# A change to a kernel

A Trainium2 kernel in Tile for eight cores. Each change is traced through the code before it is run; then its result is given, and at the end why.

## The inputs

From the reference program:

~~~python
D_MODEL = 1024
BATCH = 1
SEQ = 512
DEPTH = 1
CHUNK = 64
LEFT_CHUNKS = 8
BAND = LEFT_CHUNKS + 1
N_HEADS = 16
HEAD_DIM = 64
D_ATTN = N_HEADS * HEAD_DIM
MAX_REL = 128
D_RNN = D_MODEL
N_RG_BLOCKS = 16
RG_BLOCK = D_RNN // N_RG_BLOCKS
CONV_W = 4
RG_C = 8.0
D_FF = ((8 * D_MODEL // 3 + 255) // 256) * 256
IN_COLS = 3 * D_ATTN + 2 * D_RNN + 2 * D_MODEL
EPS = 1e-6
NEG_INF = -1e30
kernel_name = "hybrid_chunked_attn_rglru_gated_block"
_drawn_inputs = setup_float32
def setup_float32(seed: int = 0) -> dict:
    key = jax.random.key(0)
    ks = jax.random.split(key, 20)
    L = DEPTH
    def nrm(k, shape, fan_in):
        return jax.random.normal(k, shape, jnp.float32) * (fan_in ** -0.5)
    x = jax.random.normal(ks[0], (BATCH, SEQ, D_MODEL), jnp.float32)
    norm_mix_g = 1.0 + 0.05 * jax.random.normal(ks[1], (L, D_MODEL), jnp.float32)
    w_in = nrm(ks[2], (L, D_MODEL, IN_COLS), D_MODEL)
    b_merge = 0.01 * jax.random.normal(ks[3], (L, 2 * D_MODEL), jnp.float32)
    rel_table = 0.5 * jax.random.normal(ks[4], (L, N_HEADS, 2 * MAX_REL + 1), jnp.float32)
    w_attn_out = nrm(ks[5], (L, D_ATTN, D_MODEL), D_ATTN)
    conv_w = nrm(ks[6], (L, CONV_W, D_RNN), CONV_W)
    conv_b = 0.01 * jax.random.normal(ks[7], (L, D_RNN), jnp.float32)
    w_rg_r = nrm(ks[8], (L, N_RG_BLOCKS, RG_BLOCK, RG_BLOCK), RG_BLOCK)
    b_rg_r = 0.01 * jax.random.normal(ks[9], (L, D_RNN), jnp.float32)
    w_rg_i = nrm(ks[10], (L, N_RG_BLOCKS, RG_BLOCK, RG_BLOCK), RG_BLOCK)
    b_rg_i = 0.01 * jax.random.normal(ks[11], (L, D_RNN), jnp.float32)
    u = jax.random.uniform(ks[12], (L, D_RNN), jnp.float32, 0.9, 0.999)
    a0 = u ** (1.0 / RG_C)
    rg_lambda = jnp.log(a0) - jnp.log1p(-a0)
    w_rnn_out = nrm(ks[13], (L, D_RNN, D_MODEL), D_RNN)
    w_o = nrm(ks[14], (L, D_MODEL, D_MODEL), D_MODEL)
    norm_ffn_g = 1.0 + 0.05 * jax.random.normal(ks[15], (L, D_MODEL), jnp.float32)
    w_ffn_in = nrm(ks[16], (L, D_MODEL, 2 * D_FF), D_MODEL)
    w_ffn_out = nrm(ks[17], (L, D_FF, D_MODEL), D_FF)
    final_norm_g = 1.0 + 0.05 * jax.random.normal(ks[18], (D_MODEL,), jnp.float32)
    return {"x": x, "norm_mix_g": norm_mix_g, "w_in": w_in, "b_merge": b_merge,
            "rel_table": rel_table, "w_attn_out": w_attn_out, "conv_w": conv_w,
            "conv_b": conv_b, "w_rg_r": w_rg_r, "b_rg_r": b_rg_r, "w_rg_i": w_rg_i,
            "b_rg_i": b_rg_i, "rg_lambda": rg_lambda, "w_rnn_out": w_rnn_out, "w_o": w_o,
            "norm_ffn_g": norm_ffn_g, "w_ffn_in": w_ffn_in, "w_ffn_out": w_ffn_out,
            "final_norm_g": final_norm_g}
def setup_float32(seed=0):
    import zlib
    import numpy as np
    out = dict(_drawn_inputs(seed))
    spreads = {}
    factors = {'norm_mix_g': 2.9,
     'b_merge': 25.827,
     'conv_b': 3.199,
     'b_rg_r': 38.212,
     'b_rg_i': 34.542,
     'norm_ffn_g': 4.39}
    for name, (base, spread) in spreads.items():
        noise = np.random.default_rng([zlib.crc32(name.encode()), seed]).standard_normal(out[name].shape)
        drawn = base * np.exp(spread * noise) if base else spread * noise
        out[name] = __import__('jax').numpy.asarray(drawn.astype(out[name].dtype))
    for name, factor in factors.items():
        out[name] = (out[name] * factor).astype(out[name].dtype)
    return out
def setup_inputs():
    return {k: jnp.asarray(v).astype(jnp.bfloat16) for k, v in setup_float32(0).items()}
~~~

## The kernel

This version passes the check below. Lines that stand in the diff are not repeated here, as marked.

~~~python
from concourse import mybir, bass
from concourse.masks import make_identity
AX = ("core_a", "core_b", "hbm")
def input_shard_spec():
    return {
        "rel_table": (None, AX, None),
        "w_attn_out": (None, None, AX),
# ... lines 8 to 14 stand in the diff
        "b_rg_i": (None, AX),
        "rg_lambda": (None, AX),
        "w_rg_r": (None, AX, None, None),
        "w_rg_i": (None, AX, None, None),
    }
def kernel(tc, ins, outs):
    nc = tc.nc
    bf = mybir.dt.bfloat16
    f32 = mybir.dt.float32
    ACT = mybir.ActivationFunctionType
    ALU = mybir.AluOpType
    AXX = mybir.AxisListType.X
    G = [list(range(8))]
    H = 2
    EPS = 1e-6
    out = outs[0][0]
    ds = bass.ds
    import contextlib
    es = contextlib.ExitStack()
    with es:
        sb = es.enter_context(tc.sbuf_pool(name="sb", bufs=1))
        wk = es.enter_context(tc.sbuf_pool(name="wk", bufs=2))
        dr = es.enter_context(tc.tile_pool(name="dr", bufs=1, space=bass.MemoryType.DRAM))
        ps = es.enter_context(tc.psum_pool(name="ps", bufs=1))
        def pmm(name, shape=None, dt=f32, tag="A", bufs=4):
            return ps.tile(shape or [128, 512], dt, name=name, tag=tag, bufs=bufs)
        def T(name, shape, dt=bf):
            return sb.tile(shape, dt, name=name)
        x_sb = T("x_sb", [128, 4, 1024])
        xown = T("xown", [128, 4, 128])
        w_seg = [T(f"w_seg{g}", [128, 8, 128]) for g in range(7)]
        w_ao = T("w_ao", [128, 8, 128])
        w_ro = T("w_ro", [128, 8, 128])
# ... lines 48 to 192 stand in the diff
                nc.tensor.matmul(p[:], w_seg[g][:, k, :], xnT[:, k, 256 * h:256 * h + 256], start=(k == 0), stop=(k == 7))
            return p
# ... lines 195 to 254 stand in the diff
                nk = 128 * (t + 1)
                po = pmm("po", [128, 128])
                for hd in range(2):
                    r = slice(64 * hd, 64 * hd + 64)
                    sc = pmm("sc", [128, 512], tag="S", bufs=2)
                    nc.tensor.matmul(sc[:, 0:nk], qT[r, 128 * t:128 * t + 128], kT[r, 0:nk], start=True, stop=True)
                    sn = wk.tile([128, 512], f32, name="sn")
                    nm = wk.tile([128, 1], f32, name="nm", bufs=4)
                    nc.vector.tensor_tensor_reduce(sn[:, 0:nk], sc[:, 0:nk], biasT[:, hd, 512 - nk:512], 1.0, 3.0e38, ALU.add, ALU.min, nm[:])
                    pe = wk.tile([128, 512], bf, name="pe", bufs=3)
                    rs = wk.tile([128, 1], f32, name="rs", bufs=4)
                    nc.scalar.activation(pe[:, 0:nk], sn[:, 0:nk], ACT.Exp, bias=nm[:], scale=-1.0, accum_out=rs[:])
                    nc.vector.reciprocal(rs[:], rs[:])
                    dg = wk.tile([128, 128], bf, name="dg", bufs=3)
                    nc.vector.tensor_scalar(dg[:], ident[:], rs[:], None, ALU.mult)
                    pT = pmm("pT", [128, 512])
                    for j in range(t + 1):
                        nc.tensor.matmul(pT[:, 128 * j:128 * j + 128], pe[:, 128 * j:128 * j + 128], dg[:], start=True, stop=True)
                    pb = wk.tile([128, 512], bf, name="pb", bufs=3)
                    if hd == 0:
                        nc.vector.tensor_copy(pb[:, 0:nk], pT[:, 0:nk])
                    else:
                        nc.scalar.activation(pb[:, 0:nk], pT[:, 0:nk], ACT.Identity)
# ... lines 278 to 286 stand in the diff
            inc = cc.remote_dma_broadcast_einops(dst, src, remote_sem=s, repeat=pat)
            cc.wait_inc(s, inc, acquire=[dst])
        def a2a(dst, src, pat):
            s = next(sem)
            inc = cc.remote_dma_broadcast_einops(dst, src, remote_sem=s, rearrange=pat)
            cc.wait_inc(s, inc, acquire=[dst])
# ... lines 293 to 344 stand in the diff
                nc.scalar.activation(sg[0:M], t1[0:M], ACT.Silu)
# ... lines 346 to 371 stand in the diff
            pst = pmm("pst", [128, 1])
            nc.tensor.matmul(pst[:], selq[:].rearrange("p a b -> p (a b)"), ss[:], start=True, stop=True)
            mt = wk.tile([128, 1], f32, name="mt")
            nc.vector.tensor_scalar(mt[:], pst[:], 1.0 / 1024, EPS, ALU.mult, ALU.add)
            rt = wk.tile([128, 1], f32, name="rt")
            nc.gpsimd.tensor_tensor(rt[:], mt[:], mhalf[:, 0:1], ALU.pow)
# ... lines 378 to 420 stand in the diff
~~~

## The check

Each version is built for the chip and then run in the instruction-level simulator with its race detector on. The run must end, and the outputs must be finite and agree with the reference within bounds. A version can fail by a data race, a semaphore race, a deadlock, NaN or inf, wrong values, a read of memory that it has not written, or a refusal by the build. The simulator fills memory that was never written with NaN and refuses most reads of bytes that still belong to an earlier tile. Tile gives a tile its slot at its first write; tiles of one tag take their slots in the order in which the code first writes them, while other ready work may be reordered; a deadlock over slots is found when the kernel is built.

## Change 1, to the kernel above

~~~diff
--- before.py
+++ after.py
@@ -8,7 +8,7 @@
         "w_rnn_out": (None, None, AX),
         "w_o": (None, None, AX),
         "w_ffn_out": (None, AX, None),
-        "b_merge": (None, None),
+        "norm_ffn_g": (None, AX),
         "conv_w": (None, None, AX),
         "conv_b": (None, AX),
         "b_rg_r": (None, AX),
@@ -48,145 +48,204 @@
         w_oo = T("w_oo", [128, 8, 128])
         w_fi = T("w_fi", [128, 8, 2, 352])
         w_fo = T("w_fo", [128, 3, 1024])
-        vecs = T("vecs", [26, 128])
+        veca = T("veca", [9, 128])
+        vecb = T("vecb", [10, 128])
         padt = T("padt", [2, 640])
         hank = T("hank", [128, 2, 512])
         biasT = T("biasT", [128, 2, 512], f32)
         rgw = T("rgw", [128, 2, 128])
         fg = T("fg", [128, 256])
-        orall = [T(f"orall{h}", [128, 8, 2, 256]) for h in range(H)]
+        oall = [T(f"oall{h}", [128, 8, 256]) for h in range(H)]
+        rall = [T(f"rall{h}", [128, 8, 256]) for h in range(H)]
+        hres = [T(f"hres{h}", [128, 8, 32]) for h in range(H)]
         mall = [T(f"mall{h}", [128, 8, 256]) for h in range(H)]
         hall = [T(f"hall{h}", [128, 8, 256]) for h in range(H)]
         ssall = [T(f"ssall{h}", [128, 8, 2], f32) for h in range(H)]
-        prec = [T(f"prec{h}", [128, 2, 1024]) for h in range(H)]
+        prec = [T(f"prec{h}_{t}", [128, 1024]) for h in range(H) for t in range(2)]
         fin = [T(f"fin{h}", [128, 8, 256]) for h in range(H)]
-        pid = nc.sync.partition_id()
-        pid_v = nc.vector.partition_id()
         x2d = ins["x"][0]
         win = ins["w_in"][0].rearrange("(k p) n -> p k n", p=128)
-        for t in range(4):
+        def ld_x(t):
             nc.sync.dma_start(out=x_sb[:, t, :], in_=x2d[t * 128:(t + 1) * 128, :])
-        nc.scalar.dma_start(out=vecs[0:8, :], in_=ins["norm_mix_g"][0].rearrange("(k p) -> k p", p=128))
+        ld_x(0)
+        ld_x(1)
+        nc.scalar.dma_start(out=veca[0:8, :], in_=ins["norm_mix_g"][0].rearrange("(k p) -> k p", p=128))
+        nc.scalar.dma_start(out=veca[8:9, :], in_=ins["rg_lambda"][:, :])
         nc.scalar.dma_start(out=padt[:, 0:257], in_=ins["rel_table"][0])
-        nc.scalar.dma_start(out=vecs[8:16, :], in_=ins["norm_ffn_g"][0].rearrange("(k p) -> k p", p=128))
-        nc.scalar.dma_start(out=vecs[16:20, :], in_=ins["conv_w"][0])
-        nc.scalar.dma_start(out=vecs[20:21, :], in_=ins["conv_b"][:, :])
-        nc.scalar.dma_start(out=vecs[21:22, :], in_=ins["b_rg_r"][:, :])
-        nc.scalar.dma_start(out=vecs[22:23, :], in_=ins["b_rg_i"][:, :])
-        nc.scalar.dma_start(out=vecs[23:24, :], in_=ins["rg_lambda"][:, :])
-        for g in (0, 1, 2, 3):
+        pid = nc.sync.partition_id()
+        def ld_w(g):
             nc.sync.dma_start(out=w_seg[g][:], in_=win[:, :, ds(pid * 128 + g * 1024, 128)])
+        ld_w(0)
+        ld_w(1)
+        ld_x(2)
+        ld_x(3)
+        ld_w(2)
+        nc.sync.dma_start(out=vecb[0:4, :], in_=ins["conv_w"][0])
+        ld_w(3)
+        nc.sync.dma_start(out=vecb[4:5, :], in_=ins["conv_b"][:, :])
+        nc.sync.dma_start(out=vecb[5:6, :], in_=ins["b_rg_r"][:, :])
+        ld_w(4)
+        nc.sync.dma_start(out=vecb[6:7, :], in_=ins["b_rg_i"][:, :])
         bm = ins["b_merge"].rearrange("o (s c) -> (o s) c", s=2)
-        nc.sync.dma_start(out=vecs[24:26, :], in_=bm[:, ds(pid * 128, 128)])
-        for g in (4, 5, 6):
-            nc.sync.dma_start(out=w_seg[g][:], in_=win[:, :, ds(pid * 128 + g * 1024, 128)])
+        nc.sync.dma_start(out=vecb[7:9, :], in_=bm[:, ds(pid * 128, 128)])
+        nc.sync.dma_start(out=vecb[9:10, :], in_=ins["norm_ffn_g"][:, :])
         nc.gpsimd.memset(rgw[:], 0.0)
         for i, nm in enumerate(("w_rg_r", "w_rg_i")):
             for b in range(2):
                 nc.sync.dma_start(out=rgw[64 * b:64 * b + 64, i, 64 * b:64 * b + 64], in_=ins[nm][0, b])
-        nc.sync.dma_start(out=w_ao[:], in_=ins["w_attn_out"][0].rearrange("(k p) n -> p k n", p=128))
-        nc.sync.dma_start(out=w_ro[:], in_=ins["w_rnn_out"][0].rearrange("(k p) n -> p k n", p=128))
-        nc.sync.dma_start(out=w_oo[:], in_=ins["w_o"][0].rearrange("(k p) n -> p k n", p=128))
-        nc.sync.dma_start(out=xown[:], in_=x2d.rearrange("(t p) n -> p t n", p=128)[:, :, ds(pid * 128, 128)])
-        wfi = ins["w_ffn_in"][0].rearrange("(k p) n -> p k n", p=128)
-        for g in range(2):
-            nc.sync.dma_start(out=w_fi[:, :, g, :], in_=wfi[:, :, ds(pid * 352 + g * 2816, 352)])
-        wfo = ins["w_ffn_out"][0]
-        nc.sync.dma_start(out=w_fo[:, 0:2, :], in_=wfo[0:256, :].rearrange("(k p) n -> p k n", p=128))
-        nc.sync.dma_start(out=w_fo[0:96, 2, :], in_=wfo[256:352, :])
-        fgd = ins["final_norm_g"].rearrange("(q f) -> q f", q=4)
-        for q in range(4):
-            nc.sync.dma_start(out=fg[32 * q:32 * q + 32, :], in_=fgd[q:q + 1, :].broadcast_to([32, 256]))
+        ld_w(5)
+        ld_w(6)
+        def ld_tail():
+            nc.sync.dma_start(out=w_ao[:], in_=ins["w_attn_out"][0].rearrange("(k p) n -> p k n", p=128))
+            nc.sync.dma_start(out=w_ro[:], in_=ins["w_rnn_out"][0].rearrange("(k p) n -> p k n", p=128))
+            nc.sync.dma_start(out=w_oo[:], in_=ins["w_o"][0].rearrange("(k p) n -> p k n", p=128))
+            nc.sync.dma_start(out=xown[:], in_=x2d.rearrange("(t p) n -> p t n", p=128)[:, :, ds(pid * 128, 128)])
+            wfi = ins["w_ffn_in"][0].rearrange("(k p) n -> p k n", p=128)
+            for g in range(2):
+                nc.sync.dma_start(out=w_fi[:, :, g, :], in_=wfi[:, :, ds(pid * 352 + g * 2816, 352)])
+            wfo = ins["w_ffn_out"][0]
+            nc.sync.dma_start(out=w_fo[:, 0:2, :], in_=wfo[0:256, :].rearrange("(k p) n -> p k n", p=128))
+            nc.sync.dma_start(out=w_fo[0:96, 2, :], in_=wfo[256:352, :])
+            fgd = ins["final_norm_g"].rearrange("(q f) -> q f", q=4)
+            for q in range(4):
+                nc.sync.dma_start(out=fg[32 * q:32 * q + 32, :], in_=fgd[q:q + 1, :].broadcast_to([32, 256]))
         ident = T("ident", [128, 128])
         make_identity(nc, ident[:])
         onesb = T("onesb", [128, 128])
         nc.gpsimd.memset(onesb[:], 1.0)
         mhalf = T("mhalf", [128, 2], f32)
         nc.gpsimd.memset(mhalf[:], -0.5)
-        sel16 = T("sel16", [128, 16], f32)
-        nc.vector.tensor_reduce(sel16[:], ident[:].rearrange("x (r p) -> x p r", p=16), op=ALU.add, axis=AXX)
-        selt = T("selt", [128, 2, 32])
-        nc.gpsimd.memset(selt[:], 0.0)
-        for t in range(2):
-            nc.vector.tensor_copy(selt[:, t, 16 * t:16 * t + 16], sel16[:])
-        sel32 = T("sel32", [128, 32], f32)
-        nc.vector.tensor_reduce(sel32[:], ident[:].rearrange("x (r p) -> x p r", p=32), op=ALU.add, axis=AXX)
-        selq = T("selq", [128, 4, 32], f32)
-        for q in range(4):
-            nc.vector.tensor_copy(selq[:, q, :], sel32[:])
-        pv_ = pmm("pvec", [128, 1024], bf, tag="T", bufs=2)
-        nc.tensor.transpose(pv_[:, 0:26], vecs[:, :], ident[0:26, 0:26])
-        cols = T("cols", [128, 26], f32)
-        nc.vector.tensor_copy(cols[:], pv_[:, 0:26])
-        gmix = cols[:, 0:8]
-        gffn = cols[:, 8:16]
-        cw = cols[:, 16:20]
-        cb = cols[:, 20:21]
-        hcols = T("hcols", [128, 26], f32)
-        nc.vector.tensor_scalar(hcols[:], cols[:], 0.5, None, ALU.mult)
-        hbr, hbi = hcols[:, 21:22], hcols[:, 22:23]
-        hba, hbb = hcols[:, 24:25], hcols[:, 25:26]
-        lam = cols[:, 23:24]
+        warm = T("warm", [128, 1], f32)
+        nc.scalar.activation(warm[:], mhalf[:, 0:1], ACT.Square)
+        cola = T("cola", [128, 9], f32)
+        colb = T("colb", [128, 10], f32)
+        hcol = T("hcol", [128, 10], f32)
+        gmix = cola[:, 0:8]
+        lam = cola[:, 8:9]
+        cw = colb[:, 0:4]
+        cb = colb[:, 4:5]
+        hbr, hbi = hcol[:, 5:6], hcol[:, 6:7]
+        hba, hbb = hcol[:, 7:8], hcol[:, 8:9]
+        gffn = colb[:, 9:10]
+        cwd = T("cwd", [128, 4, 128])
         sp = T("sp", [128, 8], f32)
-        c_ = lambda i: sp[:, i:i + 1]
-        nc.vector.tensor_scalar(c_(0), lam, -1.0, None, ALU.mult)
-        nc.vector.tensor_tensor(c_(1), c_(0), lam, ALU.min)
-        nc.scalar.activation(c_(2), c_(1), ACT.Exp)
-        nc.vector.tensor_scalar(c_(3), c_(2), 1.0, None, ALU.add)
-        nc.scalar.activation(c_(4), c_(3), ACT.Ln)
-        nc.vector.tensor_scalar(c_(3), c_(3), -1.0, None, ALU.add)
-        nc.vector.tensor_scalar(c_(5), c_(3), 0.0, None, ALU.is_equal)
-        nc.vector.tensor_tensor(c_(4), c_(4), c_(5), ALU.add)
-        nc.vector.tensor_tensor(c_(3), c_(3), c_(5), ALU.add)
-        nc.vector.reciprocal(c_(3), c_(3))
-        nc.vector.tensor_tensor(c_(4), c_(4), c_(2), ALU.mult)
-        nc.vector.tensor_tensor(c_(4), c_(4), c_(3), ALU.mult)
-        nc.vector.tensor_scalar(c_(0), c_(0), 0.0, None, ALU.max)
-        nc.vector.tensor_tensor(c_(4), c_(4), c_(0), ALU.add)
         p4 = T("p4", [128, 1], f32)
         m4 = T("m4", [128, 1], f32)
-        nc.vector.tensor_scalar(p4[:], c_(4), 4.0, None, ALU.mult)
-        nc.vector.tensor_scalar(m4[:], c_(4), -4.0, None, ALU.mult)
-        nc.vector.tensor_copy(padt[:, 257:640], padt[:, 256:257].broadcast_to([2, 383]))
-        pad_d = dr.tile([2, 640], bf, name="pad_d")
-        nc.scalar.dma_start(out=pad_d[:, :], in_=padt[:])
-        hsrc = bass.AP(pad_d.tensor if hasattr(pad_d, "tensor") else pad_d, 1, [[1, 128], [640, 2], [1, 512]])
-        nc.scalar.dma_start(out=hank[:], in_=hsrc)
-        for hd in range(2):
-            nc.vector.tensor_scalar(biasT[:, hd, :], hank[:, hd, ::-1], -1.0, None, ALU.mult)
-            nc.vector.memset(biasT[0:64, hd, 448:512], 1.0e30)
+        def cols_a():
+            pv_ = pmm("pveca", [128, 1024], bf, tag="T", bufs=2)
+            nc.tensor.transpose(pv_[:, 0:9], veca[:, :], ident[0:9, 0:9])
+            nc.vector.tensor_copy(cola[:], pv_[:, 0:9])
+        def cols_b():
+            pv_ = pmm("pvecb", [128, 1024], bf, tag="T", bufs=2)
+            nc.tensor.transpose(pv_[:, 0:10], vecb[:, :], ident[0:10, 0:10])
+            nc.vector.tensor_copy(colb[:], pv_[:, 0:10])
+            nc.vector.tensor_scalar(hcol[:], colb[:], 0.5, None, ALU.mult)
+            for j in range(4):
+                nc.gpsimd.tensor_scalar(cwd[:, j, :], ident[:], cw[:, j:j + 1], None, ALU.mult)
+        def softplus():
+            c_ = lambda i: sp[:, i:i + 1]
+            nc.vector.tensor_scalar(c_(0), lam, -1.0, None, ALU.mult)
+            nc.vector.tensor_tensor(c_(1), c_(0), lam, ALU.min)
+            nc.scalar.activation(c_(2), c_(1), ACT.Exp)
+            nc.vector.tensor_scalar(c_(3), c_(2), 1.0, None, ALU.add)
+            nc.scalar.activation(c_(4), c_(3), ACT.Ln)
+            nc.vector.tensor_scalar(c_(3), c_(3), -1.0, None, ALU.add)
+            nc.vector.tensor_scalar(c_(5), c_(3), 0.0, None, ALU.is_equal)
+            nc.vector.tensor_tensor(c_(4), c_(4), c_(5), ALU.add)
+            nc.vector.tensor_tensor(c_(3), c_(3), c_(5), ALU.add)
+            nc.vector.reciprocal(c_(3), c_(3))
+            nc.vector.tensor_tensor(c_(4), c_(4), c_(2), ALU.mult)
+            nc.vector.tensor_tensor(c_(4), c_(4), c_(3), ALU.mult)
+            nc.vector.tensor_scalar(c_(0), c_(0), 0.0, None, ALU.max)
+            nc.vector.tensor_tensor(c_(4), c_(4), c_(0), ALU.add)
+            nc.vector.tensor_scalar(p4[:], c_(4), 4.0, None, ALU.mult)
+            nc.vector.tensor_scalar(m4[:], c_(4), -4.0, None, ALU.mult)
+        def bias_tile():
+            nc.vector.tensor_copy(padt[:, 257:640], padt[:, 256:257].broadcast_to([2, 383]))
+            pad_d = dr.tile([2, 640], bf, name="pad_d")
+            nc.sync.dma_start(out=pad_d[:, :], in_=padt[:])
+            hsrc = bass.AP(pad_d.tensor if hasattr(pad_d, "tensor") else pad_d, 1, [[1, 128], [640, 2], [1, 512]])
+            nc.sync.dma_start(out=hank[:], in_=hsrc)
+            for hd in range(2):
+                nc.vector.tensor_scalar(biasT[:, hd, :], hank[:, hd, ::-1], -1.0, None, ALU.mult)
+                nc.vector.memset(biasT[0:64, hd, 448:512], 1.0e30)
+        selt = T("selt", [128, 2, 32])
+        selq = T("selq", [128, 4, 32], f32)
+        def sel_consts():
+            sel16 = T("sel16", [128, 16], f32)
+            nc.vector.tensor_reduce(sel16[:], ident[:].rearrange("x (r p) -> x p r", p=16), op=ALU.add, axis=AXX)
+            nc.gpsimd.memset(selt[:], 0.0)
+            for t in range(2):
+                nc.vector.tensor_copy(selt[:, t, 16 * t:16 * t + 16], sel16[:])
+            sel32 = T("sel32", [128, 32], f32)
+            nc.vector.tensor_reduce(sel32[:], ident[:].rearrange("x (r p) -> x p r", p=32), op=ALU.add, axis=AXX)
+            for q in range(4):
+                nc.vector.tensor_copy(selq[:, q, :], sel32[:])
         xnT = T("xnT", [128, 8, 512])
         qT = T("qT", [128, 512])
         kT = T("kT", [128, 512])
         v_sb = T("v_sb", [128, 4, 128])
-        xr = T("xr", [128, 3 + 512], f32)
+        xr = T("xr", [128, 3 + 512])
         nc.vector.memset(xr[:, 0:3], 0.0)
         hseq = T("hseq", [128, 512], f32)
         ga = T("ga", [128, 512], f32)
         gb = T("gb", [128, 512], f32)
-        or_s = [T(f"or_s{h}", [128, 2, 256]) for h in range(H)]
+        o_s = [T(f"o_s{h}", [128, 256]) for h in range(H)]
+        r_s = [T(f"r_s{h}", [128, 256]) for h in range(H)]
+        hg_s = [T(f"hg_s{h}", [128, 256]) for h in range(H)]
+        rb0 = T("rb0", [128, 256], f32)
+        ident2 = T("ident2", [128, 128])
+        nc.gpsimd.tensor_scalar(ident2[:], ident[:], 2.0, None, ALU.mult)
         m_s = [T(f"m_s{h}", [128, 256]) for h in range(H)]
         h_s = [T(f"h_s{h}", [128, 256]) for h in range(H)]
         ss_s = [T(f"ss_s{h}", [128, 2], f32) for h in range(H)]
-        part = [T(f"part{h}", [128, 2, 1024]) for h in range(H)]
+        part = [T(f"part{h}_{t}", [128, 1024]) for h in range(H) for t in range(2)]
         y_s = [T(f"y_s{h}", [128, 256]) for h in range(H)]
-        w_fis = w_fi
         xss = T("xss", [128, 4], f32)
         xrs = T("xrs", [128, 4], f32)
+        def rstd_cols(dst, ss):
+            nc.vector.tensor_scalar(dst, ss, 1.0 / 1024, EPS, ALU.mult, ALU.add)
+            nc.gpsimd.tensor_tensor(dst, dst, mhalf[:], ALU.pow)
+        def rstd_bcast(dst, col):
+            prb = pmm("prb", [128, 2, 128])
+            for t in range(2):
+                dhi = wk.tile([128, 128], bf, name="dhi")
+                nc.vector.tensor_scalar(dhi[:], ident[:], col[:, t:t + 1], None, ALU.mult)
+                dlo = wk.tile([128, 128], bf, name="dlo")
+                nc.vector.scalar_tensor_tensor(dlo[:], ident[:], col[:, t:t + 1], dhi[:], ALU.mult, ALU.subtract)
+                nc.tensor.matmul(prb[:, t, :], onesb[:], dhi[:], start=True, stop=False)
+                nc.tensor.matmul(prb[:, t, :], onesb[:], dlo[:], start=False, stop=True)
+            nc.scalar.activation(dst.rearrange("p (t s) -> p t s", t=2), prb[:], ACT.Identity)
+        def x_sums(h):
+            for t in (2 * h, 2 * h + 1):
+                if t % 2 == 0:
+                    junk = wk.tile([128, 1024], bf, name="junk")
+                    nc.scalar.activation(junk[:], x_sb[:, t, :], ACT.Square, accum_out=xss[:, t:t + 1])
+                else:
+                    junk2 = wk.tile([128, 1024], bf, name="junk2")
+                    nc.vector.tensor_tensor_reduce(junk2[:], x_sb[:, t, :], x_sb[:, t, :], 1.0, 0.0, ALU.mult, ALU.add, xss[:, t:t + 1])
+            c = slice(2 * h, 2 * h + 2)
+            rstd_cols(xrs[:, c], xss[:, c])
+        def x_transpose(t, src):
+            pt = pmm("pt", [128, 8, 128], bf, tag="T", bufs=2)
+            for k in range(8):
+                nc.tensor.transpose(pt[:, k, :], src[:, 128 * k:128 * k + 128], ident[:])
+            o = slice(128 * t, 128 * t + 128)
+            nc.vector.tensor_tensor(xnT[:, 0:4, o], pt[:, 0:4, :], gmix[:, 0:4].unsqueeze(2).broadcast_to([128, 4, 128]), ALU.mult)
+            for k in range(4, 8):
+                nc.scalar.activation(xnT[:, k, o], pt[:, k, :], ACT.Identity, scale=gmix[:, k:k + 1])
         def stage_x(h):
-            for t in (2 * h, 2 * h + 1):
-                junk = wk.tile([128, 1024], bf, name="junk")
-                nc.scalar.activation(junk[:], x_sb[:, t, :], ACT.Square, accum_out=xss[:, t:t + 1])
-            c = slice(2 * h, 2 * h + 2)
-            nc.vector.tensor_scalar(xrs[:, c], xss[:, c], 1.0 / 1024, EPS, ALU.mult, ALU.add)
-            nc.gpsimd.tensor_tensor(xrs[:, c], xrs[:, c], mhalf[:], ALU.pow)
-            for t in (2 * h, 2 * h + 1):
-                xn = wk.tile([128, 1024], bf, name="xn")
-                nc.vector.tensor_scalar(xn[:], x_sb[:, t, :], xrs[:, t:t + 1], None, ALU.mult)
-                pt = pmm("pt", [128, 8, 128], bf, tag="T", bufs=2)
-                for k in range(8):
-                    nc.tensor.transpose(pt[:, k, :], xn[:, 128 * k:128 * k + 128], ident[:])
-                nc.vector.tensor_tensor(xnT[:, :, 128 * t:128 * t + 128], pt[:], gmix.unsqueeze(2).broadcast_to([128, 8, 128]), ALU.mult)
+            if h == 0:
+                for t in range(2):
+                    x_transpose(t, x_sb[:, t, :])
+                x_sums(0)
+                rstd_bcast(rb0[:], xrs[:, 0:2])
+            else:
+                x_sums(1)
+                for t in (2, 3):
+                    xn = wk.tile([128, 1024], bf, name="xn")
+                    nc.vector.tensor_scalar(xn[:], x_sb[:, t, :], xrs[:, t:t + 1], None, ALU.mult)
+                    x_transpose(t, xn[:])
         def proj(g, h, name):
             p = pmm(name, [128, 256])
             for k in range(8):
@@ -195,60 +254,96 @@
         def stage_qkv(h):
             c = slice(256 * h, 256 * h + 256)
             pq = proj(0, h, "pq")
-            nc.scalar.activation(qT[:, c], pq[:], ACT.Identity, scale=-0.125)
+            if h == 0:
+                nc.vector.scalar_tensor_tensor(qT[:, c], pq[:], -0.125, rb0[:], ALU.mult, ALU.mult)
+            else:
+                nc.scalar.activation(qT[:, c], pq[:], ACT.Identity, scale=-0.125)
             pk = proj(1, h, "pk")
-            nc.vector.tensor_copy(kT[:, c], pk[:])
+            if h == 0:
+                nc.vector.tensor_tensor(kT[:, c], pk[:], rb0[:], ALU.mult)
+            else:
+                nc.scalar.activation(kT[:, c], pk[:], ACT.Identity)
             pv = pmm("pv", [128, 2, 128])
             for t in range(2):
                 for k in range(8):
                     nc.tensor.matmul(pv[:, t, :], xnT[:, k, 256 * h + 128 * t:256 * h + 128 * t + 128], w_seg[2][:, k, :], start=(k == 0), stop=(k == 7))
-            nc.scalar.activation(v_sb[:, 2 * h:2 * h + 2, :], pv[:], ACT.Identity)
-        def stage_rnn(h):
+            if h == 0:
+                for t in range(2):
+                    nc.scalar.activation(v_sb[:, t, :], pv[:, t, :], ACT.Identity, scale=xrs[:, t:t + 1])
+            else:
+                nc.scalar.activation(v_sb[:, 2:4, :], pv[:], ACT.Identity)
+        def evac_bf(dst, p, h):
+            if h == 0:
+                nc.vector.tensor_tensor(dst, p[:], rb0[:], ALU.mult)
+            else:
+                nc.scalar.activation(dst, p[:], ACT.Identity)
+        av = [None] * H
+        mu = [None] * H
+        g1 = [None] * H
+        th = [None] * H
+        gl = [None] * H
+        def F(name):
+            return wk.tile([128, 256], f32, name=name)
+        def rnn_a(h):
             s0 = 256 * h
             pxr = proj(3, h, "pxr")
-            nc.scalar.activation(xr[:, 3 + s0:3 + s0 + 256], pxr[:], ACT.Identity)
-            xc = wk.tile([128, 256], f32, name="xc")
-            nc.vector.tensor_scalar(xc[:], xr[:, s0:s0 + 256], cw[:, 0:1], cb, ALU.mult, ALU.add)
-            for j in range(1, 4):
-                nc.vector.scalar_tensor_tensor(xc[:], xr[:, s0 + j:s0 + j + 256], cw[:, j:j + 1], xc[:], ALU.mult, ALU.add)
+            evac_bf(xr[:, 3 + s0:3 + s0 + 256], pxr, h)
+            pxc = pmm("pxc", [128, 256])
+            for j in range(4):
+                nc.tensor.matmul(pxc[:], cwd[:, j, :], xr[:, s0 + j:s0 + j + 256], start=(j == 0), stop=(j == 3))
             xcb = wk.tile([128, 256], bf, name="xcb")
-            nc.gpsimd.tensor_copy(xcb[:], xc[:])
+            nc.scalar.activation(xcb[:], pxc[:], ACT.Identity, bias=cb)
+            xc = F("xc")
+            nc.vector.tensor_scalar(xc[:], pxc[:], cb, None, ALU.add)
             pri = pmm("pri", [128, 2, 256])
             for i in range(2):
                 nc.tensor.matmul(pri[:, i, :], rgw[:, i, :], xcb[:], start=True, stop=True)
-            tr = wk.tile([128, 256], f32, name="tr")
+            tr = F("tr")
             nc.scalar.activation(tr[:], pri[:, 0, :], ACT.Tanh, bias=hbr, scale=0.5)
-            ti = wk.tile([128, 256], f32, name="ti")
+            av[h] = F("av")
+            nc.scalar.activation(av[h][:], tr[:], ACT.Exp, bias=m4[:], scale=m4[:])
+            tau = F("tau")
+            nc.scalar.activation(tau[:], tr[:], ACT.Tanh, bias=p4[:], scale=p4[:])
+            a2 = F("a2")
+            nc.scalar.activation(a2[:], av[h][:], ACT.Square)
+            ti = F("ti")
             nc.scalar.activation(ti[:], pri[:, 1, :], ACT.Tanh, bias=hbi, scale=0.5)
-            av = wk.tile([128, 256], f32, name="av")
-            nc.scalar.activation(av[:], tr[:], ACT.Exp, bias=m4[:], scale=m4[:])
-            tau = wk.tile([128, 256], f32, name="tau")
-            nc.scalar.activation(tau[:], tr[:], ACT.Tanh, bias=p4[:], scale=p4[:])
-            a2 = wk.tile([128, 256], f32, name="a2")
-            nc.gpsimd.tensor_tensor(a2[:], av[:], av[:], ALU.mult)
-            wv = wk.tile([128, 256], f32, name="wv")
+            wv = F("wv")
             nc.vector.scalar_tensor_tensor(wv[:], a2[:], 1.0, tau[:], ALU.add, ALU.mult)
-            mu = wk.tile([128, 256], f32, name="mu")
-            nc.scalar.activation(mu[:], wv[:], ACT.Sqrt)
-            g1 = wk.tile([128, 256], f32, name="g1")
-            nc.vector.scalar_tensor_tensor(g1[:], ti[:], 1.0, xc[:], ALU.add, ALU.mult)
-            bx = wk.tile([128, 256], f32, name="bx")
-            nc.vector.scalar_tensor_tensor(bx[:], g1[:], 0.5, mu[:], ALU.mult, ALU.mult)
-            nc.vector.tensor_tensor_scan(hseq[:, s0:s0 + 256], av[:], bx[:], hseq[:, s0 - 1:s0] if h else 0.0, ALU.mult, ALU.add)
+            g1[h] = F("g1")
+            nc.vector.scalar_tensor_tensor(g1[h][:], ti[:], 1.0, xc[:], ALU.add, ALU.mult)
+            return wv
+        def rnn_g(h):
             pg = proj(4, h, "pg")
-            x2 = wk.tile([128, 256], f32, name="x2")
-            nc.scalar.activation(x2[:], pg[:], ACT.Square)
+            if h == 0:
+                gx = F("gx")
+                nc.vector.tensor_tensor(gx[:], pg[:], rb0[:], ALU.mult)
+            else:
+                gx = pg
+            x2 = F("x2")
+            nc.scalar.activation(x2[:], gx[:], ACT.Square)
             nc.vector.tensor_scalar(x2[:], x2[:], 0.044715, 1.0, ALU.mult, ALU.add)
-            nc.vector.tensor_tensor(x2[:], x2[:], pg[:], ALU.mult)
-            th = wk.tile([128, 256], f32, name="th")
-            nc.scalar.activation(th[:], x2[:], ACT.Tanh, scale=0.7978845608028654)
-            gl = wk.tile([128, 256], f32, name="gl")
-            nc.vector.scalar_tensor_tensor(gl[:], th[:], 1.0, pg[:], ALU.add, ALU.mult)
-            nc.vector.scalar_tensor_tensor(or_s[h][:, 1, :], hseq[:, s0:s0 + 256], 0.5, gl[:], ALU.mult, ALU.mult)
+            nc.vector.tensor_tensor(x2[:], x2[:], gx[:], ALU.mult)
+            th[h] = F("th")
+            nc.scalar.activation(th[h][:], x2[:], ACT.Tanh, scale=0.7978845608028654)
+            gl[h] = F("gl")
+            nc.vector.scalar_tensor_tensor(gl[h][:], th[h][:], 1.0, gx[:], ALU.add, ALU.mult)
+        def rnn_b(h, wv):
+            s0 = 256 * h
+            mu[h] = F("mu")
+            nc.scalar.activation(mu[h][:], wv[:], ACT.Sqrt)
+            bx = F("bx")
+            nc.vector.scalar_tensor_tensor(bx[:], g1[h][:], 0.5, mu[h][:], ALU.mult, ALU.mult)
+            nc.vector.tensor_tensor_scan(hseq[:, s0:s0 + 256], av[h][:], bx[:], hseq[:, s0 - 1:s0] if h else 0.0, ALU.mult, ALU.add)
+            nc.vector.scalar_tensor_tensor(r_s[h][:], hseq[:, s0:s0 + 256], 0.5, gl[h][:], ALU.mult, ALU.mult)
         def stage_gates(h):
             c = slice(256 * h, 256 * h + 256)
             for g, dst, hb in ((5, ga, hba), (6, gb, hbb)):
                 p = proj(g, h, "pgt")
+                if h == 0:
+                    gt = F("gt")
+                    nc.vector.tensor_tensor(gt[:], p[:], rb0[:], ALU.mult)
+                    p = gt
                 nc.scalar.activation(dst[:, c], p[:], ACT.Tanh, bias=hb, scale=0.5)
         def stage_attn(h):
             for t in (2 * h, 2 * h + 1):
@@ -278,9 +373,9 @@
                     for j in range(t + 1):
                         nc.tensor.matmul(po[r, :], v_sb[:, j, r], pb[:, 128 * j:128 * j + 128], start=(j == 0), stop=(j == t))
                 tt = t - 2 * h
-                nc.vector.tensor_copy(or_s[h][:, 0, 128 * tt:128 * tt + 128], po[:])
-        shared = [t[:] for grp in (orall, mall, hall, ssall, prec, fin) for t in grp]
-        cc = es.enter_context(tc.collective(replica_groups=G, shared_outs=shared, sems=6 * H))
+                nc.vector.tensor_copy(o_s[h][:, 128 * tt:128 * tt + 128], po[:])
+        shared = [t[:] for grp in (oall, rall, mall, hall, hres, ssall, prec, fin) for t in grp]
+        cc = es.enter_context(tc.collective(replica_groups=G, shared_outs=shared, sems=9 * H))
         sem = iter(cc.sems)
         def gather(dst, src, pat):
             s = next(sem)
@@ -293,52 +388,43 @@
         def stage_ya(h):
             c = slice(256 * h, 256 * h + 256)
             py = pmm("py", [128, 2, 256])
-            for i, w in ((0, w_ao), (1, w_ro)):
+            for i, w, src in ((0, w_ao, oall), (1, w_ro, rall)):
                 for k in range(8):
-                    nc.tensor.matmul(py[:, i, :], w[:, k, :], orall[h][:, k, i, :], start=(k == 0), stop=(k == 7))
+                    nc.tensor.matmul(py[:, i, :], w[:, k, :], src[h][:, k, :], start=(k == 0), stop=(k == 7))
             m0 = wk.tile([128, 256], f32, name="m0")
             nc.vector.scalar_tensor_tensor(m0[:], ga[:, c], 1.0, py[:, 0, :], ALU.add, ALU.mult)
             m1 = wk.tile([128, 256], f32, name="m1")
             nc.vector.scalar_tensor_tensor(m1[:], gb[:, c], 1.0, py[:, 1, :], ALU.add, ALU.mult)
-            m2 = wk.tile([128, 256], f32, name="m2")
-            nc.vector.tensor_tensor(m2[:], m0[:], m1[:], ALU.add)
-            nc.vector.tensor_scalar(m_s[h][:], m2[:], 0.5, None, ALU.mult)
+            nc.vector.tensor_tensor(m_s[h][:], m0[:], m1[:], ALU.add)
         def stage_h(h):
             ph = pmm("ph", [128, 256])
             for k in range(8):
                 nc.tensor.matmul(ph[:], w_oo[:, k, :], mall[h][:, k, :], start=(k == 0), stop=False)
             for t in range(2):
-                nc.tensor.matmul(ph[:, 128 * t:128 * t + 128], xown[:, 2 * h + t, :], ident[:], start=False, stop=(t == 1))
-            nc.scalar.activation(h_s[h][:], ph[:], ACT.Identity)
+                nc.tensor.matmul(ph[:, 128 * t:128 * t + 128], xown[:, 2 * h + t, :], ident2[:], start=False, stop=(t == 1))
+            hgc = wk.tile([128, 1], f32, name="hgc")
+            nc.vector.tensor_scalar(hgc[:], gffn, 0.5, None, ALU.mult)
+            nc.scalar.activation(hg_s[h][:], ph[:], ACT.Identity, scale=hgc[:])
             sq = wk.tile([128, 256], bf, name="sq")
-            nc.scalar.activation(sq[:], ph[:], ACT.Square)
+            nc.scalar.activation(sq[:], ph[:], ACT.Square, scale=0.5)
             pss = pmm("pss", [128, 2])
             for t in range(2):
                 nc.tensor.matmul(pss[:, t:t + 1], sq[:, 128 * t:128 * t + 128], onesb[:, 0:1], start=True, stop=True)
             nc.vector.tensor_copy(ss_s[h][:], pss[:])
+            nc.vector.tensor_scalar(h_s[h][:], ph[:], 0.5, None, ALU.mult)
         def stage_ffn(h):
             ms = wk.tile([128, 2], f32, name="ms")
             nc.vector.tensor_reduce(ms[:], ssall[h][:].rearrange("p r t -> p t r"), op=ALU.add, axis=AXX)
-            nc.vector.tensor_scalar(ms[:], ms[:], 1.0 / 1024, EPS, ALU.mult, ALU.add)
-            rst = wk.tile([128, 2], f32, name="rst")
-            nc.gpsimd.tensor_tensor(rst[:], ms[:], mhalf[:], ALU.pow)
-            prb = pmm("prb", [128, 2, 128])
-            for t in range(2):
-                dhi = wk.tile([128, 128], bf, name="dhi")
-                nc.vector.tensor_scalar(dhi[:], ident[:], rst[:, t:t + 1], None, ALU.mult)
-                dlo = wk.tile([128, 128], bf, name="dlo")
-                nc.vector.scalar_tensor_tensor(dlo[:], ident[:], rst[:, t:t + 1], dhi[:], ALU.mult, ALU.subtract)
-                nc.tensor.matmul(prb[:, t, :], onesb[:], dhi[:], start=True, stop=False)
-                nc.tensor.matmul(prb[:, t, :], onesb[:], dlo[:], start=False, stop=True)
+            rstd_cols(ms[:], ms[:])
             rb = wk.tile([128, 256], f32, name="rb")
-            nc.scalar.activation(rb[:].rearrange("p (t s) -> p t s", t=2), prb[:], ACT.Identity)
+            rstd_bcast(rb[:], ms[:])
             hid = wk.tile([128, 3, 256], bf, name="hid")
             for i in range(3):
                 M = 96 if i == 2 else 128
                 pgu = pmm("pgu", [128, 2, 256])
                 for g in range(2):
                     for k in range(8):
-                        nc.tensor.matmul(pgu[0:M, g, :], w_fis[:, k, g, 128 * i:128 * i + M], hall[h][:, k, :], start=(k == 0), stop=(k == 7))
+                        nc.tensor.matmul(pgu[0:M, g, :], w_fi[:, k, g, 128 * i:128 * i + M], hall[h][:, k, :], start=(k == 0), stop=(k == 7))
                 t1 = wk.tile([128, 256], f32, name="t1")
                 nc.vector.tensor_tensor(t1[0:M], pgu[0:M, 0, :], rb[0:M], ALU.mult)
                 sg = wk.tile([128, 256], bf, name="sg")
@@ -346,26 +432,27 @@
                 u1 = wk.tile([128, 256], bf, name="u1")
                 nc.vector.tensor_tensor(u1[0:M], pgu[0:M, 1, :], rb[0:M], ALU.mult)
                 nc.vector.tensor_tensor(hid[0:M, i, :], sg[0:M], u1[0:M], ALU.mult)
-            for t in range(2):
-                for n in range(2):
-                    pf = pmm("pf", [128, 512])
-                    for i in range(3):
-                        M = 96 if i == 2 else 128
-                        nc.tensor.matmul(pf[:], hid[0:M, i, 128 * t:128 * t + 128], w_fo[0:M, i, 512 * n:512 * n + 512], start=(i == 0), stop=(i == 2))
-                    if n == 0:
-                        nc.vector.tensor_copy(part[h][:, t, 0:512], pf[:])
-                    else:
-                        nc.scalar.activation(part[h][:, t, 512:1024], pf[:], ACT.Identity)
+            return hid
+        def ffn_out(h, hid, t):
+            for n in range(2):
+                pf = pmm("pf", [128, 512])
+                for i in range(3):
+                    M = 96 if i == 2 else 128
+                    hv = hid[0:M, i, :].rearrange("m (s t p) -> m s t p", s=8, t=2)[:, :, t, :]
+                    nc.tensor.matmul(pf[:], hv, w_fo[0:M, i, 512 * n:512 * n + 512], start=(i == 0), stop=(i == 2))
+                if n == 0:
+                    nc.vector.tensor_copy(part[2 * h + t][:, 0:512], pf[:])
+                else:
+                    nc.scalar.activation(part[2 * h + t][:, 512:1024], pf[:], ACT.Identity)
+            a2a(prec[2 * h + t][:], part[2 * h + t][:], "R (S p) f -> S (R p) f")
         def stage_final(h):
-            hd_ = wk.tile([128, 8, 2, 16], bf, name="hd_")
-            nc.vector.tensor_copy(hd_[:], hall[h][:].rearrange("p r (t s) -> p r t s", t=2)[:, :, :, ds(pid_v * 16, 16)])
             pfin = pmm("pfin", [128, 256])
             for q in range(4):
                 o = slice(32 * q, 32 * q + 32)
+                for j in range(2):
+                    nc.tensor.matmul(pfin[o, 128 * j:128 * j + 128], hres[h][:, 2 * q + j, :], ident[:], start=(j == 0), stop=False, skip_group_check=True)
                 for t in range(2):
-                    nc.tensor.matmul(pfin[o, :], selt[:, t, :], prec[h][:, t, 256 * q:256 * q + 256], start=(t == 0), stop=False, skip_group_check=True)
-                for j in range(2):
-                    nc.tensor.matmul(pfin[o, 128 * j:128 * j + 128], hd_[:, 2 * q + j, :, :].rearrange("p t s -> p (t s)"), ident[:], start=False, stop=(j == 1), skip_group_check=True)
+                    nc.tensor.matmul(pfin[o, :], selt[:, t, :], prec[2 * h + t][:, 256 * q:256 * q + 256], start=False, stop=(t == 1), skip_group_check=True)
             jk = wk.tile([128, 256], f32, name="jk")
             ss = wk.tile([128, 1], f32, name="fss")
             nc.scalar.activation(jk[:], pfin[:], ACT.Square, accum_out=ss[:])
@@ -378,43 +465,57 @@
             nc.vector.scalar_tensor_tensor(y_s[h][:], pfin[:], rt[:], fg[:], ALU.mult, ALU.mult)
         def store(h):
             for q in range(4):
-                for t in range(2):
-                    b = 32 * q + 16 * t
-                    r0 = 256 * h + 128 * t
-                    nc.sync.dma_start(
-                        out=out[r0:r0 + 128, 256 * q:256 * q + 256].rearrange("(r p) f -> p r f", p=16),
-                        in_=fin[h][b:b + 16, :, :])
+                eng = nc.sync if q % 2 == 0 else nc.scalar
+                eng.dma_start(
+                    out=out[256 * h:256 * h + 256, 256 * q:256 * q + 256].rearrange("(r p) f -> p r f", p=32),
+                    in_=fin[h][32 * q:32 * q + 32, :, :])
+        def e_gather(dst, src, h):
+            gather(dst[h][:], src[h][:], "R p f -> S p R f")
+        cols_a()
         stage_x(0)
         stage_qkv(0)
+        softplus()
+        bias_tile()
+        cols_b()
+        wv0 = rnn_a(0)
+        stage_attn(0)
+        e_gather(oall, o_s, 0)
         stage_x(1)
-        stage_rnn(0)
-        stage_attn(0)
-        gather(orall[0][:], or_s[0][:], "R p a f -> S p R a f")
+        rnn_g(0)
+        rnn_b(0, wv0)
+        e_gather(rall, r_s, 0)
+        ld_tail()
+        sel_consts()
+        stage_qkv(1)
+        wv1 = rnn_a(1)
+        stage_attn(1)
+        e_gather(oall, o_s, 1)
         stage_gates(0)
-        stage_qkv(1)
-        for k in range(8):
-            nc.vector.tensor_scalar(w_fis[:, k, :, :], w_fi[:, k, :, :], gffn[:, k:k + 1], None, ALU.mult)
-        stage_rnn(1)
+        rnn_g(1)
+        rnn_b(1, wv1)
+        e_gather(rall, r_s, 1)
         stage_ya(0)
-        gather(mall[0][:], m_s[0][:], "R p f -> S p R f")
-        stage_attn(1)
-        gather(orall[1][:], or_s[1][:], "R p a f -> S p R a f")
+        e_gather(mall, m_s, 0)
         stage_gates(1)
         stage_h(0)
-        gather(hall[0][:], h_s[0][:], "R p f -> S p R f")
+        e_gather(hall, hg_s, 0)
         gather(ssall[0][:], ss_s[0][:], "R p f -> S p R f")
+        a2a(hres[0][:], h_s[0][:], "R p (S s) -> S p R s")
         stage_ya(1)
-        gather(mall[1][:], m_s[1][:], "R p f -> S p R f")
-        stage_ffn(0)
-        a2a(prec[0][:], part[0][:], "R (S p) t f -> S (R p) t f")
+        e_gather(mall, m_s, 1)
         stage_h(1)
-        gather(hall[1][:], h_s[1][:], "R p f -> S p R f")
+        e_gather(hall, hg_s, 1)
         gather(ssall[1][:], ss_s[1][:], "R p f -> S p R f")
+        a2a(hres[1][:], h_s[1][:], "R p (S s) -> S p R s")
+        hid0 = stage_ffn(0)
+        ffn_out(0, hid0, 0)
+        ffn_out(0, hid0, 1)
         stage_final(0)
-        gather(fin[0][:], y_s[0][:], "R p f -> S p R f")
+        e_gather(fin, y_s, 0)
         store(0)
-        stage_ffn(1)
-        a2a(prec[1][:], part[1][:], "R (S p) t f -> S (R p) t f")
+        hid1 = stage_ffn(1)
+        ffn_out(1, hid1, 0)
+        ffn_out(1, hid1, 1)
         stage_final(1)
-        gather(fin[1][:], y_s[1][:], "R p f -> S p R f")
+        e_gather(fin, y_s, 1)
         store(1)
~~~

### Trace

1. The hunks, in order.
 - Shard spec: `b_merge` goes, `norm_ffn_g` becomes `(None, AX)`.
 - Tiles: `vecs` becomes `veca` [9,128] and `vecb` [10,128]. `orall` becomes `oall` and `rall`. `hres` is new. `prec` and `part` become four tiles each.
 - Loads are reordered, with a late `ld_tail()`. The column set-up becomes functions, with `cwd`, `rb0`, `ident2`, `hg_s`, `warm` and `junk2` new. `xr` becomes bf16.
 - `stage_x(0)` transposes raw x and applies `rb0` at evacuation. The conv moves to TensorE. The rnn stage splits in three, and `gx` and `gt` are new wk tags.
 - `sems=9 * H`. `m_s` loses its 0.5, `ident2` doubles the residual, and gffn moves into `hg_s`.
 - `hres` arrives by `a2a`, the FFN output is strided by token, and `store` uses p=32 on two queues. The call order changes.

2. Shard spec. Can `b_merge` still be cut at `ds(pid * 128, 128)`? `x` and `w_in` are absent from the spec and are read whole with `pid` offsets, so an absent name is whole. `bm` is [2,1024]. `norm_ffn_g` is now [1,128] per core and fills `vecb[9:10, :]`.

3. Rows of `vecb`: 0:4, 4, 5, 6, 7:9 and 9 are all written, so the transpose of ten rows reads nothing unwritten. `veca` gets 0:8 and 8:9. The nine-column bf16 transpose has an odd count. The Trainium skill says that an odd count zeroes the half-word after the last element. That is column 9 of `pv_`, which `cola[:], pv_[:, 0:9]` does not read.

4. First half. `x_transpose(0..1)` puts raw x times gmix into `xnT`. `rb0` comes from `rstd_bcast(rb0[:], xrs[:, 0:2])` before its readers. q, k, xr, gx and gt multiply by `rb0`, and v scales per token by `xrs[:, t:t + 1]`, whose partitions are tokens. Each projection with h == 0 is normalised once. In `prb`, t=1 starts after t=0 stops, so clearing the bits loses no sum.

5. Conv. `cwd[:, j, :]` is diag(cw_j), symmetric, so `pxc` is the sum of cw_j times `xr[s0+j ...]`. For h=0, j=0 columns 0:256 are read, of which 0:3 come from the memset. For h=1, j=0 columns 256:512 are read, of which 256:259 come from half 0. `cols_b()` runs before `rnn_a(0)`, and `softplus()` follows `cols_a()`, so `p4`, `m4` and `cwd` are written in time.

6. Factor of two. `m_s` holds m0+m1, twice the old value. `xown` times `ident2` is 2x, so `ph` is 2h. `hgc` is 0.5·gffn, the square has scale 0.5, and `h_s` is 0.5·ph. Partitions of `ph` are the core's own 128 features, which match the sharded gffn. All factors cancel.

7. Token order. `"R p (S s) -> S p R s"` gives core S tokens 32S..32S+31. In `ffn_out`, row 16s+p of `part[2h+t]` is token 32s+16t+p. After `"R (S p) f -> S (R p) f"` core S holds those with p in 0..15 on partition 16R+p. `selt[:, t, :]` sums over R into row 16t+p, which is token 32S+16t+p and equals column 16t+p of `hres`. For R=7, t=1 partitions 112..127 go to rows 16..31. `store` writes token 32r+p. They agree.

8. `pfin` bits. For q=0, j=0 starts and clears bank × quadrant, j=1 overwrites columns 128:256 where bits are clear, then both `selt` matmuls add over 256 columns. q=3 does the same in quadrant 96:128. Every column is written before it is accumulated.

9. Semaphores per half: oall, rall, mall, hall, ssall, hres, prec ×2, fin, which is 9. `sems=9 * H` gives 18 and `next(sem)` is called 18 times, each semaphore once.

10. Slots. PSUM tags are A 4, S 2 and T 2, eight banks. `av`, `g1`, `gl`, `th` and `mu` have two slots and two halves. `wv0` is read in `rnn_b(0)` before `wv1` is written. For h=1 `pg` stays in a bank only until `gl[1]` is computed, with no later A tile needed for that. No cycle appears.

11. Space. Many tags were added, so do they fit? sb, bytes per partition:
 - x_sb 8192, xown 1024, w_seg 14336, w_ao/ro/oo 6144, w_fi 11264, w_fo 6144: 47104.
 - veca and vecb 512, padt 1280, hank 2048, biasT 4096, rgw 512, fg 512: 56064.
 - oall 8192, rall 8192, hres 1024, mall 8192, hall 8192, ssall 128, prec 8192, fin 8192: 106368.
 - ident and onesb 512, small columns 128, cwd 1024, sp/p4/m4 40, selectors 832: 108904.
 - xnT 8192, qT/kT 2048, v_sb 1024, xr 1030, hseq/ga/gb 6144: 127342.
 - o_s/r_s/hg_s 3072, rb0 1024, ident2 256, m_s/h_s 2048, ss_s 16, part 8192, y_s 1024, xss/xrs 32: 143006.

12. wk, two slots unless named:
 - junk, junk2, xn: 12288.
 - fifteen f32 [128,256] tags (xc, tr, av, tau, a2, ti, wv, g1, gx, x2, th, gl, mu, bx, gt): 30720, sum 43008.
 - xcb 1024, dhi/dlo 1024, sn 4096, nm/rs 32, pe and pb at three slots 6144, dg 768: 56096.
 - m0/m1 4096, hgc 8, sq 1024, ms 16, rb 2048, hid 3072, t1 2048, sg/u1 2048, jk 2048, fss/mt/rt 24: 72528.
 Both pools together: 215534 bytes, before any padding.

13. The limit. The Trainium skill gives 224 KiB active per partition, less a 16 KiB DMA-descriptor scratch: 229376 − 16384 = 212992. The sum is 2542 bytes above that. Does the old version fit the same count? Its sb lacks hres, cwd, hg_s, rb0, ident2 and one vecs tile but has a wider xr, about 139.5 thousand. Its wk lacks junk2, gx and gt but has m2 and hd_, about 67.4 thousand. That is near 207 thousand, below the limit, consistent with passing. Each pool entry has its own tag and keeps its slots while both pools stay open in `es`, so no tag's bytes serve another.

14. Remaining operands. `hv` is a two-level stationary pattern [M,8,16]; the ISA patterns are up to 4-D. GpSimd touches only SBUF in the `cwd` and `ident2` lines. The scratch size is stated only as the default carve-out, which leaves some doubt on step 13.

15. Weighing. Arithmetic, token order, bits and semaphores all close. The one fault found is the space total, which would be met at build on every schedule. The forecast is a refusal by the build for lack of SBUF, with doubt about the exact usable figure.

Verdict before the run: the build refuses it (chance of passing: 36 in 100).

### Result

The version was refused by the build.

~~~text
AssertionError: matmul: the stationary operand (lhsT) lowers to [[768, 128], [32, 8], [1, 16]], which must be a [K, M] pattern with exactly one free dimension (got 3 dims including the partition dim); slice or rearrange lhsT so its free dims merge (the compiler back end: "RHS AP can only have one free dimension")
~~~

## Trying a fix

The message refuses a stationary operand that lowers to [[768, 128], [32, 8], [1, 16]]. `hid` is [128, 3, 256], so a partition row is 768 elements. The change's `hv` line splits 256 as (s t p) with s=8, t=2, p=16 and takes one t: eight runs of 16 at a step of 32. They cannot merge into the one free dimension that `matmul` demands, and step 14 of the trace wrongly let them through. The repair here is to supply the same token order, row 16s+p, as one free dimension of 128 columns. Dropping the stride at `hv` alone would break the order that `prec`, `selt`, `hres` and `store` share. Writing `hid` already grouped by t, one VectorE product per t, keeps that order and adds no tile. The other stationary operands in the printed lines have one mergeable free dimension.

~~~diff
--- before.py
+++ after.py
@@ -432,5 +432,8 @@
                 u1 = wk.tile([128, 256], bf, name="u1")
                 nc.vector.tensor_tensor(u1[0:M], pgu[0:M, 1, :], rb[0:M], ALU.mult)
-                nc.vector.tensor_tensor(hid[0:M, i, :], sg[0:M], u1[0:M], ALU.mult)
+                for t in range(2):
+                    sv = sg[0:M, :].rearrange("m (s t p) -> m s t p", s=8, t=2)[:, :, t, :]
+                    uv = u1[0:M, :].rearrange("m (s t p) -> m s t p", s=8, t=2)[:, :, t, :]
+                    nc.vector.tensor_tensor(hid[0:M, i, 128 * t:128 * t + 128].rearrange("m (s p) -> m s p", s=8), sv, uv, ALU.mult)
             return hid
         def ffn_out(h, hid, t):
@@ -439,5 +442,5 @@
                 for i in range(3):
                     M = 96 if i == 2 else 128
-                    hv = hid[0:M, i, :].rearrange("m (s t p) -> m s t p", s=8, t=2)[:, :, t, :]
+                    hv = hid[0:M, i, 128 * t:128 * t + 128]
                     nc.tensor.matmul(pf[:], hv, w_fo[0:M, i, 512 * n:512 * n + 512], start=(i == 0), stop=(i == 2))
                 if n == 0:
~~~

`hv` becomes 128 columns at step 1, one free dimension, and column 16s+p still holds token 32s+16t+p. The products read and write two free dimensions each and cover all 256 columns of `hid`. No tile, semaphore or PSUM bank is added. The main risk is a fault hidden behind the first: steps 11 to 13 count 215534 bytes against 212992, so a refusal for space may follow. Chance of passing: 48 in 100.

The patched version was refused by the build.

~~~text
ValueError: Not enough space for pool "wk" with 71.3125 kb per partition, max_allocated=0 in MemoryType.SB. There was 67.90625 kb per partition left
Pool allocated at kernel.py:36
~~~

### A second try, on top of the first

The first fault is gone: no stationary operand is refused now. The space fault it hid shows, which steps 11 to 13 of the trace found. The message gives `wk` 71.3125 kb, 73024 bytes: the 72528 of step 12 plus 496, as small tiles round up to 32 bytes per slot. Its 67.90625 kb left is 69536 bytes, so 3488 are missing. The change set this off with tiles such as `junk2`, whose own tag takes two slots of 2048 bytes. `junk` and `junk2` have one shape and dtype, and nothing reads either; only `xss` is kept. One tag for both returns 4096 bytes, leaving 608, and keeps the sums split between ScalarE and VectorE. Giving up `gx` or `gt` would touch values that are read.

~~~diff
--- before.py
+++ after.py
@@ -223,5 +223,5 @@
                     nc.scalar.activation(junk[:], x_sb[:, t, :], ACT.Square, accum_out=xss[:, t:t + 1])
                 else:
-                    junk2 = wk.tile([128, 1024], bf, name="junk2")
+                    junk2 = wk.tile([128, 1024], bf, name="junk")
                     nc.vector.tensor_tensor_reduce(junk2[:], x_sb[:, t, :], x_sb[:, t, :], 1.0, 0.0, ALU.mult, ALU.add, xss[:, t:t + 1])
             c = slice(2 * h, 2 * h + 2)
~~~

`wk` falls to 68928 bytes, under the 69536 left. Four scratch tiles now pass through two slots; each has one writer and no reader, and the squares need only `x_sb`, so the third waits only for one of the first two and no slot cycle forms. What remains is a race or wrong value that the two build refusals hid, most likely around the new `a2a` sends. The arithmetic and token order have been recounted. Chance of passing: 70 in 100.

The patched version passed the check.

The patched version passed, so both faults are cured for the check; it was not run on a chip. The first patch is borne out by its refusal moving on to space. The shared tag adds an order: the `junk` tiles of `x_sums(1)` wait for those of `x_sums(0)`. The regrouped write makes two VectorE products per `i` where there was one. Token order, `a2a` and the split of the sums are kept.

## Why change 1 failed

Here the two free levels of the pattern do not merge, since the outer step of 32 is not the inner extent of 16, and by the first message lhsT must be [K, M] with exactly one free dimension. The Trainium skill's operand layout of up to four dimensions is the general form; the message is narrower for this operand. Before the change the same product stood in `stage_ffn`, and its operand was the contiguous `hid[0:M, i, 128 * t:128 * t + 128]`, and `hd_` merged through `"p t s -> p (t s)"`, since all of its 2 × 16 columns were taken.

The second rule is about space. All tags, where no tile has `offset=`, of SBUF pools that are open together must fit in one partition, each tag at its slot count times its largest tile, rounded up to 32 bytes. The limit of about 208 KiB is the Trainium skill's active size less the DMA scratch. Before the change there were no `junk2`, `gx` and `gt` tags, and the sum lay near 207 thousand bytes.

On a chip. The build refuses this version, so no program exists and nothing reaches a chip.

The trace in hindsight. The outcome was foreseen, but the message that came first was not: step 15 rests on space, while the first refusal names the `hv` operand.

Step 14 is false in what it concludes about `hv`: "`hv` is a two-level stationary pattern [M,8,16]; the ISA patterns are up to 4-D" was taken as closing it. Step 15's "The one fault found is the space total" follows from that.

Steps 11 to 13 hold, and the first try's run bore them out. Before padding, 143006 + 72528 = 215534, which is 2542 above 212992. By the message the excess is 3488, so all that lies outside `wk` takes 212992 − 69536 = 143456, which is 450 above the 143006 of step 11. Rounding the small `sb` tiles up to 32 bytes explains 290 of these; the printed lines do not show where the other 160 lie. The space fault was real and stood behind the first one; the patched version has neither.

To carry over. When a change makes a matmul's stationary operand a strided slice of a tile, check that its free levels merge into one step and count; a permutation that does not merge can be made where the tile is written, as here, or in a copy. A fault found in one step, such as a space total over the limit, does not excuse the other steps: the build reports first whichever it meets first.
